# A change to a kernel

A Trainium2 kernel in Tile for eight cores. Each change is traced through the code before it is run; then its result is given, and at the end why.

## The inputs

From the reference program:

~~~python
D_MODEL = 1024
BATCH = 1
SEQ = 2048
DEPTH = 1
CONV_WIDTH = D_MODEL
CONV_KERNEL = 31
HEAD_DIM = 64
N_Q_HEADS = 16
N_KV_HEADS = 4
GROUP = N_Q_HEADS // N_KV_HEADS
ATTN_WIDTH = N_Q_HEADS * HEAD_DIM
KV_WIDTH = N_KV_HEADS * HEAD_DIM
WINDOW = 128
BLOCK = 128
ROPE_THETA = 10000.0
RMS_EPS = 1e-5
LN_EPS = 1e-5
N_BRANCHES = 2
SECTION_WIDTHS = (
    2 * CONV_WIDTH,
    CONV_WIDTH,
    ATTN_WIDTH,
    KV_WIDTH,
    KV_WIDTH,
    ATTN_WIDTH,
    N_BRANCHES * D_MODEL,
)
SPLIT_POINTS = tuple(int(v) for v in np.cumsum(SECTION_WIDTHS)[:-1])
IN_WIDTH = sum(SECTION_WIDTHS)
kernel_name = "hybrid_conformer_conv_swa_sink_gated_block"
_drawn_inputs = setup_float32
def setup_float32(seed: int = 0) -> dict:
    key = jax.random.key(0)
    ks = jax.random.split(key, 13)
    f32 = jnp.float32
    x = jax.random.normal(ks[0], (BATCH, SEQ, D_MODEL), f32)
    norm_g = 1.0 + 0.02 * jax.random.normal(ks[1], (DEPTH, D_MODEL), f32)
    w_in = jax.random.normal(ks[2], (DEPTH, D_MODEL, IN_WIDTH), f32) * D_MODEL ** -0.5
    conv_dw_w = jax.random.normal(ks[3], (DEPTH, CONV_KERNEL, CONV_WIDTH), f32) * CONV_KERNEL ** -0.5
    conv_dw_b = 0.02 * jax.random.normal(ks[4], (DEPTH, CONV_WIDTH), f32)
    conv_ln_g = 1.0 + 0.02 * jax.random.normal(ks[5], (DEPTH, CONV_WIDTH), f32)
    conv_ln_b = 0.02 * jax.random.normal(ks[6], (DEPTH, CONV_WIDTH), f32)
    w_conv_out = jax.random.normal(ks[7], (DEPTH, CONV_WIDTH, D_MODEL), f32) * CONV_WIDTH ** -0.5
    attn_sinks = 0.5 * jax.random.normal(ks[8], (DEPTH, N_Q_HEADS), f32)
    w_attn_out = jax.random.normal(ks[9], (DEPTH, ATTN_WIDTH, D_MODEL), f32) * ATTN_WIDTH ** -0.5
    w_out = jax.random.normal(ks[10], (DEPTH, D_MODEL, D_MODEL), f32) * D_MODEL ** -0.5
    final_norm_g = 1.0 + 0.02 * jax.random.normal(ks[11], (D_MODEL,), f32)
    return {"x": x, "norm_g": norm_g, "w_in": w_in, "conv_dw_w": conv_dw_w,
            "conv_dw_b": conv_dw_b, "conv_ln_g": conv_ln_g, "conv_ln_b": conv_ln_b,
            "w_conv_out": w_conv_out, "attn_sinks": attn_sinks, "w_attn_out": w_attn_out,
            "w_out": w_out, "final_norm_g": final_norm_g}
def setup_float32(seed=0):
    import zlib
    import numpy as np
    out = dict(_drawn_inputs(seed))
    spreads = {}
    factors = {'norm_g': 8.0,
     'conv_dw_b': 25.215,
     'conv_ln_g': 108.55,
     'conv_ln_b': 106.38,
     'attn_sinks': 200.0,
     'final_norm_g': 22.616}
    for name, (base, spread) in spreads.items():
        noise = np.random.default_rng([zlib.crc32(name.encode()), seed]).standard_normal(out[name].shape)
        drawn = base * np.exp(spread * noise) if base else spread * noise
        out[name] = __import__('jax').numpy.asarray(drawn.astype(out[name].dtype))
    for name, factor in factors.items():
        out[name] = (out[name] * factor).astype(out[name].dtype)
    return out
def setup_inputs():
    return {k: jnp.asarray(v).astype(jnp.bfloat16) for k, v in setup_float32(0).items()}
~~~

## The kernel

This version passes the check below. Lines that stand in the diff are not repeated here, as marked.

~~~python
# ... lines 1 to 7 stand in the diff
ACT = mybir.ActivationFunctionType
ALU = mybir.AluOpType
AX = mybir.AxisListType
P = 128
D = 1024
S = 2048
R = 256
KT = 8
HALO = 128
ROWS = R + HALO
# ... lines 18 to 23 stand in the diff
def _tables():
    pos = np.arange(-HALO, S, dtype=np.float32)
    inv = (10000.0 ** (-np.arange(0, 64, 2, dtype=np.float32) / 64)).astype(np.float32)
    ang = pos[None, :] * inv[:, None]
    cos = np.tile(np.cos(ang), (4, 1)).astype(np.float32)
    sin = np.tile(np.sin(ang), (4, 1)).astype(np.float32)
    perm = np.zeros((P, P), np.float32)
    for m in range(P):
        if m % 64 < 32:
            perm[m + 32, m] = -1.0
        else:
            perm[m - 32, m] = 1.0
    ident = np.eye(P, dtype=np.float32)
    q = np.arange(P)[:, None]
# ... lines 38 to 44 stand in the diff
    return cos, sin, consts, upper, core
def kernel(tc, ins, outs):
# ... lines 47 to 66 stand in the diff
        def psum(shape, dt=F32):
# ... lines 68 to 222 stand in the diff
                for j in range(4):
                    g = 4 * i + j
                    PE.matmul(pc[32 * j:32 * j + 32, :], lhsT=wc[:, g, tg, :],
# ... lines 226 to 289 stand in the diff
        for i in range(KT):
            PE.matmul(pm[:], lhsT=ones[:], rhs=cv[:, i, :], start=(i == 0), stop=(i == KT - 1))
        pe2 = psum([P, R])
        for i in range(KT):
            PE.matmul(pe2[:], lhsT=ones[:], rhs=cq[:, i, :], start=(i == 0), stop=(i == KT - 1))
        mu = cpool.tile([P, R], F32, name="mu")
        A.activation(out=mu[:], in_=pm[:], func=ACT.Copy)
        var = cpool.tile([P, R], F32, name="var")
        V.tensor_tensor(out=var[:], in0=mu[:], in1=mu[:], op=ALU.mult)
        V.tensor_tensor(out=var[:], in0=pe2[:], in1=var[:], op=ALU.subtract)
        V.tensor_scalar(out=var[:], in0=var[:], scalar1=0.0, scalar2=1e-5, op0=ALU.max, op1=ALU.add)
# ... lines 301 to 379 stand in the diff
~~~

## The check

Each version is built for the chip and then run in the instruction-level simulator with its race detector on. The run must end, and the outputs must be finite and agree with the reference within bounds. A version can fail by a data race, a semaphore race, a deadlock, NaN or inf, wrong values, a read of memory that it has not written, or a refusal by the build. The simulator fills memory that was never written with NaN and refuses most reads of bytes that still belong to an earlier tile. Tile gives a tile its slot at its first write; tiles of one tag take their slots in the order in which the code first writes them, while other ready work may be reordered; a deadlock over slots is found when the kernel is built.

## Change 1, to the kernel above

~~~diff
--- before.py
+++ after.py
@@ -1,7 +1,11 @@
+import contextlib
+import ml_dtypes
 import numpy as np
 import concourse.bass as bass
 import concourse.tile as tile
 from concourse import mybir
+from concourse.libnrt import PhysicalAddress, logical_to_physical_core_id
+from concourse.replica_groups import get_dma_mask_from_physical
 BF = mybir.dt.bfloat16
 F32 = mybir.dt.float32
 U32 = mybir.dt.uint32
@@ -18,6 +22,7 @@
 GL0 = 96
 GN = ROWS - GL0
 GPAD = 292
+HN = 286
 C_GATE, C_Q, C_K, C_V, C_AG, C_MC, C_MA = 2048, 3072, 4096, 4352, 4608, 5632, 6656
 def input_shard_spec():
     return {}
@@ -38,7 +43,7 @@
     j = np.arange(P)[None, :]
     upper = (j > q).astype(np.float32)
     m32 = (np.arange(P)[:, None] % 32 == np.arange(32)[None, :]).astype(np.float32) * 0.5
-    consts = np.concatenate([ident, perm, upper.T, 1.0 - upper.T, m32], axis=1)
+    consts = np.concatenate([ident, perm, upper.T, m32], axis=1).astype(ml_dtypes.bfloat16)
     core = np.zeros((8, P, 2), np.float32)
     core[1:, :, 0] = 1.0
     core[0, :, 1] = -1e30
@@ -47,20 +52,19 @@
     nc = tc.nc
     V, A, G, PE = nc.vector, nc.scalar, nc.gpsimd, nc.tensor
     cos_np, sin_np, consts_np, upper_np, core_np = _tables()
+    consts_d = nc.inline_tensor(consts_np, name="consts_tab")
     cos_d = nc.inline_tensor(cos_np, name="cos_tab")
     sin_d = nc.inline_tensor(sin_np, name="sin_tab")
-    consts_d = nc.inline_tensor(consts_np, name="consts_tab")
     upper_d = nc.inline_tensor(upper_np.astype(np.uint32), name="upper_tab")
     core_d = nc.inline_tensor(core_np, name="core_tab")
     x_d = ins["x"].rearrange("b s d -> (b s) d")
     w_in = ins["w_in"].rearrange("o (kt p) e -> p (o kt) e", p=P)
     out_d = outs[0].rearrange("b s d -> (b s) d")
-    import contextlib
     with contextlib.ExitStack() as es:
         cpool = es.enter_context(tc.tile_pool(name="const", bufs=1))
         apool = es.enter_context(tc.tile_pool(name="act", bufs=1))
-        wpool = es.enter_context(tc.tile_pool(name="w", bufs=5))
-        tpool = es.enter_context(tc.tile_pool(name="tmp", bufs=3))
+        tpool = es.enter_context(tc.tile_pool(name="tmp", bufs=2))
+        wpool = es.enter_context(tc.tile_pool(name="w", bufs=7))
         ps = es.enter_context(tc.tile_pool(name="ps", bufs=4, space=bass.MemoryType.PSUM))
         ps2 = es.enter_context(tc.tile_pool(name="ps2", bufs=4, space=bass.MemoryType.PSUM))
         dpool = es.enter_context(tc.tile_pool(name="dram", bufs=1, space=bass.MemoryType.DRAM))
@@ -68,155 +72,227 @@
             return ps.tile(shape, dt, name="mm", tag="mm")
         def psum2(shape, dt=F32):
             return ps2.tile(shape, dt, name="at", tag="at")
+        def ftmp(n=R, dt=F32):
+            return tpool.tile([P, n], dt, name="f", tag="f", bufs=6)
+        cb = cpool.tile([P, 3 * P + 32], BF, name="cb")
+        nc.scalar.dma_start(out=cb[:], in_=consts_d[:, :])
+        ident, perm, upT, m32 = cb[:, 0:P], cb[:, P:2 * P], cb[:, 2 * P:3 * P], cb[:, 3 * P:]
         pid = nc.sync.partition_id()
+        own = pid * R
         xt = apool.tile([P, 3, D], BF, name="xt")
-        own = pid * R
         nc.sync.dma_start(out=xt[:, 1, :], in_=x_d[bass.ds(own, P), :])
         nc.sync.dma_start(out=xt[:, 2, :], in_=x_d[bass.ds(own + P, P), :])
         halo0 = ((pid + 7) % 8) * R + P
         nc.sync.dma_start(out=xt[:, 0, :], in_=x_d[bass.ds(halo0, P), :])
         core_t = cpool.tile([P, 2], F32, name="core_t")
         nc.sync.dma_start(out=core_t[:], in_=core_d[bass.ds(pid, 1), :, :].rearrange("o p c -> p (o c)"))
-        cf = cpool.tile([P, 4 * P + 32], F32, name="cf")
-        nc.scalar.dma_start(out=cf[:], in_=consts_d[:, :])
-        cb = cpool.tile([P, 4 * P + 32], BF, name="cb")
-        V.tensor_copy(out=cb[:], in_=cf[:])
-        ident, perm, upT, loT, m32 = cb[:, 0:P], cb[:, P:2 * P], cb[:, 2 * P:3 * P], cb[:, 3 * P:4 * P], cb[:, 4 * P:]
-        gvec = cpool.tile([P, 5, KT], BF, name="gvec")
+        vrow = cpool.tile([32, P], BF, name="vrow")
         for i, nm in enumerate(["norm_g", "conv_dw_b", "conv_ln_g", "conv_ln_b"]):
-            nc.scalar.dma_start(out=gvec[:, i, :], in_=ins[nm].rearrange("o (t p) -> p (o t)", p=P),
-                                allow_slow_non_contiguous=True)
-        mhalf = cpool.tile([P, 1], F32, name="mhalf")
-        V.memset(mhalf[:], -0.5)
-        wt8 = cpool.tile([8, 32, 4, 32], BF, name="wt8")
+            G.dma_start(out=vrow[8 * i:8 * i + 8, :], in_=ins[nm].rearrange("o (t p) -> (o t) p", p=P))
+        wt8 = wpool.tile([8, 32, 4, 32], BF, name="wt8", tag="wch")
         V.memset(wt8[:], 0.0)
         dw = ins["conv_dw_w"].rearrange("o k c -> (o k) c")
         for s in range(4):
             n = 8 if s < 3 else 7
-            nc.scalar.dma_start(out=wt8[0:n, :, s, :], in_=dw[s:s + 4 * (n - 1) + 1:4, :].rearrange("t (g c) -> t g c", c=32))
-        chunk_cols = [0, 1024, 512, 1536, C_Q, C_K, C_Q + 512, C_GATE, C_GATE + 512, C_AG, C_AG + 512,
-                      C_MC, C_MC + 512, C_MA, C_MA + 512]
+            G.dma_start(out=wt8[0:n, :, s, :], in_=dw[s:s + 4 * (n - 1) + 1:4, :].rearrange("t (g c) -> t g c", c=32))
+        up_u = cpool.tile([P, P], U32, name="up_u")
+        G.dma_start(out=up_u[:], in_=upper_d[:, :])
+        skb = cpool.tile([P, 16], BF, name="skb")
+        G.dma_start(out=skb[:], in_=ins["attn_sinks"].broadcast_to([P, 16]))
         chunks = {}
-        def load_chunk(c0):
+        def load_chunk(c0, parts=1):
             t = wpool.tile([P, KT, 512], BF, name="wch", tag="wch")
-            nc.sync.dma_start(out=t[:], in_=w_in[:, :, c0:c0 + 512])
+            n = 512 // parts
             chunks[c0] = t
-        def wcol(c0, n=P):
-            b = c0 // 512 * 512
-            return chunks[b], c0 - b
-        for c0 in chunk_cols[:4]:
-            load_chunk(c0)
+            return [lambda i=i: nc.sync.dma_start(out=t[:, :, i * n:(i + 1) * n], in_=w_in[:, :, c0 + i * n:c0 + (i + 1) * n])
+                    for i in range(parts)]
+        lb, la = load_chunk(1024, 2), load_chunk(0, 2)
+        for i in range(2):
+            lb[i]()
+            la[i]()
+        for c0 in (1536, 512):
+            load_chunk(c0)[0]()
         ropet = cpool.tile([P, 2, ROWS], F32, name="ropet")
         nc.sync.dma_start(out=ropet[:, 0, :], in_=cos_d[:, bass.ds(own, ROWS)])
         nc.sync.dma_start(out=ropet[:, 1, :], in_=sin_d[:, bass.ds(own, ROWS)])
-        up_u = cpool.tile([P, P], U32, name="up_u")
-        nc.scalar.dma_start(out=up_u[:], in_=upper_d[:, :])
-        sink8 = cpool.tile([P, 16], BF, name="sinkb")
-        nc.scalar.dma_start(out=sink8[:], in_=ins["attn_sinks"].broadcast_to([P, 16]))
-        fg = cpool.tile([P, D], BF, name="fg")
-        nc.scalar.dma_start(out=fg[:], in_=ins["final_norm_g"].rearrange("(o d) -> o d", o=1).broadcast_to([P, D]))
-        sk = cpool.tile([P, 16], F32, name="sk")
-        V.tensor_copy(out=sk[:], in_=sink8[:])
+        mhalf = cpool.tile([P, 1], F32, name="mhalf")
+        V.memset(mhalf[:], -0.5)
+        ones = cpool.tile([P, P], BF, name="ones")
+        V.memset(ones[:], 1.0 / 1024)
+        vps = psum2([P, 32], BF)
+        PE.transpose(vps[:], vrow[:], ident[0:32, 0:32])
         gv = cpool.tile([P, 4, KT], F32, name="gv")
-        V.tensor_copy(out=gv[:], in_=gvec[:, 0:4, :])
+        V.tensor_copy(out=gv[:].rearrange("p a b -> p (a b)"), in_=vps[:])
         ng, bdw, lng, lnb = gv[:, 0, :], gv[:, 1, :], gv[:, 2, :], gv[:, 3, :]
-        hgb = cpool.tile([P, 2, KT], F32, name="hgb")
-        V.tensor_scalar(out=hgb[:], in0=gv[:, 2:4, :], scalar1=0.5, scalar2=None, op0=ALU.mult)
         hT = apool.tile([P, KT, ROWS], BF, name="hT")
         ss = cpool.tile([P, 3], F32, name="ss")
         for j in (1, 2, 0):
-            junk = tpool.tile([P, D], BF, name="junk", tag="junk")
+            junk = tpool.tile([P, D], BF, name="junk", tag="junk", bufs=1)
             A.activation(out=junk[:], in_=xt[:, j, :], func=ACT.Square, accum_out=ss[:, j:j + 1])
             rs = tpool.tile([P, 1], F32, name="rs", tag="rs")
             V.tensor_scalar(out=rs[:], in0=ss[:, j:j + 1], scalar1=1.0 / D, scalar2=1e-5, op0=ALU.mult, op1=ALU.add)
             G.tensor_tensor(out=rs[:], in0=rs[:], in1=mhalf[:], op=ALU.pow)
             if j == 0:
                 V.tensor_tensor(out=rs[:], in0=rs[:], in1=core_t[:, 0:1], op=ALU.mult)
-            xn = tpool.tile([P, D], BF, name="xn", tag="junk")
+            xn = tpool.tile([P, D], BF, name="xn", tag="xn")
             V.tensor_scalar(out=xn[:], in0=xt[:, j, :], scalar1=rs[:, 0:1], scalar2=None, op0=ALU.mult)
             tp = psum2([P, KT, P], BF)
             for k in range(KT):
                 PE.transpose(tp[:, k, :], xn[:, k * P:(k + 1) * P], ident)
-            V.tensor_tensor(out=hT[:, :, j * P:(j + 1) * P], in0=tp[:],
-                            in1=ng.unsqueeze(2).broadcast_to([P, KT, P]), op=ALU.mult)
+            for hf in range(2):
+                ks = slice(hf * 4, hf * 4 + 4)
+                V.tensor_tensor(out=hT[:, ks, j * P:(j + 1) * P], in0=tp[:, ks, :],
+                                in1=ng[:, ks].unsqueeze(2).broadcast_to([P, 4, P]), op=ALU.mult)
+        def proj(out, c0, r0, n):
+            w, o = chunks[c0 // 512 * 512], c0 % 512
+            for k in range(KT):
+                PE.matmul(out, lhsT=w[:, k, o:o + P], rhs=hT[:, k, r0:r0 + n], start=(k == 0), stop=(k == KT - 1))
+        hg = apool.tile([P, KT, GPAD], BF, name="hg")
+        G.memset(hg[:, :, GN:GPAD], 0.0)
+        hgd = dpool.tile([D, GPAD], BF, name="hgd")
+        hsh = apool.tile([P, 32, HN], BF, name="hsh", tag="hsh")
+        def glu_evac(i, pb, pa):
+            tb = ftmp(GN)
+            A.activation(out=tb[:], in_=pb[:], func=ACT.Tanh, scale=0.5)
+            V.scalar_tensor_tensor(out=hg[:, i, 0:GN], in0=tb[:], scalar=1.0, in1=pa[:], op0=ALU.add, op1=ALU.mult)
+        def glu_shift(half):
+            i0 = half * 4
+            G.dma_start(out=hgd[i0 * P:(i0 + 4) * P, :].rearrange("(t p) c -> p t c", p=P), in_=hg[:, i0:i0 + 4, :])
+            for s in range(4):
+                G.dma_start(out=hsh[32 * s:32 * s + 32, i0 * 4:i0 * 4 + 16, :],
+                            in_=hgd[i0 * P:(i0 + 4) * P, s:s + HN].rearrange("(g c) t -> c g t", c=32))
+        tiles = [(psum([P, GN]), psum([P, GN])) for _ in range(2)]
+        for (r0, n) in ((HALO, P), (2 * P, P), (GL0, 32)):
+            for i in range(2):
+                proj(tiles[i][0][:, r0 - GL0:r0 - GL0 + n], 1024 + i * P, r0, n)
+                proj(tiles[i][1][:, r0 - GL0:r0 - GL0 + n], i * P, r0, n)
+        for i in range(2):
+            glu_evac(i, *tiles[i])
+        for i in range(2, 8):
+            pb = psum([P, GN])
+            proj(pb[:], 1024 + i * P, GL0, GN)
+            pa = psum([P, GN])
+            proj(pa[:], i * P, GL0, GN)
+            glu_evac(i, pb, pa)
+            if i % 4 == 3:
+                glu_shift(i // 4)
         wsp = psum2([P, 32, 8], BF)
         for g in range(32):
             PE.transpose(wsp[:, g, :], wt8[:, g, :, :].rearrange("t s c -> t (s c)"), ident[0:8, 0:8])
         wsh = cpool.tile([P, 32, 8], BF, name="wsh")
         V.tensor_copy(out=wsh[:], in_=wsp[:])
-        wc = cpool.tile([P, 32, 8, 32], BF, name="wc")
-        for q in range(4):
-            G.tensor_tensor(out=wc[:, q * 8:q * 8 + 8].rearrange("p g t c -> p (g t) c"),
-                            in0=wsh[:, q * 8:q * 8 + 8].rearrange("p g t -> p (g t)").unsqueeze(2).broadcast_to([P, 64, 32]),
-                            in1=m32.unsqueeze(1).broadcast_to([P, 64, 32]), op=ALU.mult)
-        def proj(out, c0, r0, n):
-            w, o = wcol(c0)
-            for k in range(KT):
-                lhsT = w[:, k, o:o + P]
-                PE.matmul(out, lhsT=lhsT, rhs=hT[:, k, r0:r0 + n], start=(k == 0), stop=(k == KT - 1))
-        hg = apool.tile([P, KT, GPAD], BF, name="hg")
-        G.memset(hg[:, :, GN:GPAD], 0.0)
-        hgd = dpool.tile([D, GPAD], BF, name="hgd")
-        HN = 286
-        hsh = apool.tile([P, 32, HN], BF, name="hsh")
-        for half in range(2):
-            for ii in range(4):
-                i = half * 4 + ii
-                pb = psum([P, GN])
-                proj(pb[:], 1024 + i * P, GL0, GN)
-                pa = psum([P, GN])
-                proj(pa[:], i * P, GL0, GN)
-                tb = tpool.tile([P, GN], F32, name="tb", tag="f", bufs=8)
-                A.activation(out=tb[:], in_=pb[:], func=ACT.Tanh, scale=0.5)
-                V.scalar_tensor_tensor(out=hg[:, i, 0:GN], in0=tb[:], scalar=1.0, in1=pa[:], op0=ALU.add, op1=ALU.mult)
-            i0 = half * 4
-            nc.scalar.dma_start(out=hgd[i0 * P:(i0 + 4) * P, :].rearrange("(t p) c -> p t c", p=P), in_=hg[:, i0:i0 + 4, :])
-            for s in range(4):
-                nc.scalar.dma_start(out=hsh[32 * s:32 * s + 32, i0 * 4:i0 * 4 + 16, :],
-                                    in_=hgd[i0 * P:(i0 + 4) * P, s:s + HN].rearrange("(g c) t -> c g t", c=32))
-        for c0 in chunk_cols[4:]:
-            load_chunk(c0)
+        wc = apool.tile([P, 32, 8, 32], BF, name="wc", tag="wcb")
+        for q in range(8):
+            G.tensor_tensor(out=wc[:, q * 4:q * 4 + 4].rearrange("p g t c -> p (g t) c"),
+                            in0=wsh[:, q * 4:q * 4 + 4].rearrange("p g t -> p (g t)").unsqueeze(2).broadcast_to([P, 32, 32]),
+                            in1=m32.unsqueeze(1).broadcast_to([P, 32, 32]), op=ALU.mult)
+        for c0 in (C_K, C_Q, C_Q + 512, C_AG, C_AG + 512, C_GATE, C_GATE + 512, C_MC, C_MC + 512, C_MA, C_MA + 512):
+            load_chunk(c0)[0]()
+        sk = cpool.tile([P, 16], F32, name="sk")
+        V.tensor_copy(out=sk[:].rearrange("p (g h t) -> p g h t", g=4, h=2), in_=skb[:].rearrange("p (g t h) -> p g h t", g=4, h=2))
+        nsk = cpool.tile([P, 16], F32, name="nsk")
+        V.tensor_scalar(out=nsk[:], in0=sk[:], scalar1=-1.0, scalar2=None, op0=ALU.mult)
+        hgb = cpool.tile([P, 2, KT], F32, name="hgb")
+        V.tensor_scalar(out=hgb[:], in0=gv[:, 2:4, :], scalar1=0.5, scalar2=None, op0=ALU.mult)
+        fg = cpool.tile([P, D], BF, name="fg")
+        G.dma_start(out=fg[:], in_=ins["final_norm_g"].rearrange("(o d) -> o d", o=1).broadcast_to([P, D]))
         qr = apool.tile([P, 8, R], BF, name="qr")
         kr = apool.tile([P, 2, ROWS], BF, name="kr")
         kd = apool.tile([P, 4, ROWS], BF, name="kd")
+        vt = apool.tile([P, 3, 256], BF, name="vt")
+        vd = apool.tile([P, 2, 256], BF, name="vd")
         def rope(dst, pq, r0, n):
             qb = tpool.tile([P, n], BF, name="qb", tag="qb")
             A.activation(out=qb[:], in_=pq, func=ACT.Copy)
             pr = psum2([P, n])
             PE.matmul(pr[:], lhsT=perm, rhs=qb[:], start=True, stop=True)
-            t1 = tpool.tile([P, n], F32, name="t1", tag="f", bufs=8)
-            t2 = tpool.tile([P, n], F32, name="t2", tag="f", bufs=8)
+            t1, t2 = ftmp(n), ftmp(n)
             V.tensor_tensor(out=t1[:], in0=pq, in1=ropet[:, 0, r0:r0 + n], op=ALU.mult)
             V.tensor_tensor(out=t2[:], in0=pr[:], in1=ropet[:, 1, r0:r0 + n], op=ALU.mult)
             G.tensor_tensor(out=dst, in0=t1[:], in1=t2[:], op=ALU.add)
-        vt = apool.tile([P, 3, 256], BF, name="vt")
-        for kt in range(2):
-            if kt == 0:
-                for kk in range(2):
-                    pk = psum([P, ROWS])
-                    proj(pk[:], C_K + kk * P, 0, ROWS)
-                    rope(kr[:, kk, :], pk[:], 0, ROWS)
-                kdv = kd[:].rearrange("p (a b) t -> p a b t", b=2)
-                for b in range(2):
-                    for half in range(2):
-                        nc.scalar.dma_start(out=kdv[half * 64:half * 64 + 64, :, b, :], in_=kr[b * 64:b * 64 + 64, :, :])
-            for hh in range(4):
-                pq = psum([P, R])
-                proj(pq[:], C_Q + (kt * 4 + hh) * P, HALO, R)
-                rope(qr[:, kt * 4 + hh, :], pq[:], HALO, R)
+        for kk in range(2):
+            pk = psum([P, ROWS])
+            proj(pk[:], C_K + kk * P, 0, ROWS)
+            rope(kr[:, kk, :], pk[:], 0, ROWS)
+        kdv = kd[:].rearrange("p (a b) t -> p a b t", b=2)
+        for b in range(2):
+            for half in range(2):
+                nc.sync.dma_start(out=kdv[half * 64:half * 64 + 64, :, b, :], in_=kr[b * 64:b * 64 + 64, :, :])
+        for hh in range(8):
+            pq = psum([P, R])
+            proj(pq[:], C_Q + hh * P, HALO, R)
+            rope(qr[:, hh, :], pq[:], HALO, R)
         for j in range(3):
             pv = psum([P, 256])
-            w, o = wcol(C_V)
+            w, o = chunks[C_K], C_V - C_K
             for k in range(KT):
                 PE.matmul(pv[:], lhsT=hT[:, k, j * P:(j + 1) * P], rhs=w[:, k, o:o + 256], start=(k == 0), stop=(k == KT - 1))
             A.activation(out=vt[:, j, :], in_=pv[:], func=ACT.Copy, scale=2.0)
-        cv = apool.tile([P, KT, R], BF, name="cv")
-        cq = apool.tile([P, KT, R], BF, name="cq")
+        G.tensor_tensor(out=vd[:], in0=vt[:, 0:2, :], in1=vt[:, 1:3, :], op=ALU.subtract)
         sgc = apool.tile([P, KT, R], BF, name="sgc")
         sga = apool.tile([P, KT, R], BF, name="sga")
         oT = apool.tile([P, KT, R], BF, name="oT")
-        ones = cpool.tile([P, P], BF, name="ones")
-        V.memset(ones[:], 1.0 / 1024)
+        def gate(dst, c0):
+            pg = psum([P, R])
+            proj(pg[:], c0, HALO, R)
+            tg_ = ftmp()
+            A.activation(out=tg_[:], in_=pg[:], func=ACT.Tanh, scale=0.5)
+            V.scalar_tensor_tensor(out=dst, in0=tg_[:], scalar=1.0, in1=pg[:], op0=ALU.add, op1=ALU.mult)
+        for i in range(8):
+            gate(sga[:, i, :], C_AG + i * P)
+        def attn(rt, g):
+            sts = [psum2([P, 2, 256]), psum2([P, 2, 256])]
+            for t in range(2):
+                for half in range(2):
+                    lo = 64 * half
+                    PE.matmul(sts[half][:, t, :], lhsT=qr[lo:lo + 64, 2 * g + t, rt * P:(rt + 1) * P],
+                              rhs=kd[lo:lo + 64, g, rt * P:rt * P + 256], start=True, stop=True,
+                              skip_group_check=True)
+            mx = tpool.tile([P, 4], F32, name="mx", tag="mx")
+            for half in range(2):
+                st = sts[half]
+                if rt == 0:
+                    V.tensor_scalar(out=st[:, :, 0:P], in0=st[:, :, 0:P], scalar1=core_t[:, 1:2], scalar2=None, op0=ALU.add)
+                V.copy_predicated(out=st[:, :, P:256], mask=up_u[:].unsqueeze(1).broadcast_to([P, 2, P]), data=st[:, :, 0:P])
+                V.tensor_reduce(out=mx[:, half * 2:half * 2 + 2], in_=st[:, :, P:256], axis=AX.X, op=ALU.max)
+            nb = tpool.tile([P, 4], F32, name="nb", tag="nb")
+            V.scalar_tensor_tensor(out=nb[:], in0=mx[:], scalar=-0.125, in1=nsk[:, g * 4:g * 4 + 4], op0=ALU.mult, op1=ALU.min)
+            esk = tpool.tile([P, 4], F32, name="esk", tag="esk")
+            V.tensor_tensor(out=esk[:], in0=sk[:, g * 4:g * 4 + 4], in1=nb[:], op=ALU.add)
+            A.activation(out=esk[:], in_=esk[:], func=ACT.Exp)
+            pb = tpool.tile([P, 4, P], BF, name="pb", tag="pb")
+            dn = tpool.tile([P, 4], F32, name="dn", tag="dn")
+            for half in range(2):
+                for t in range(2):
+                    c = half * 2 + t
+                    A.activation(out=pb[:, c, :], in_=sts[half][:, t, P:256], func=ACT.Exp, scale=0.125,
+                                 bias=nb[:, c:c + 1], accum_out=dn[:, c:c + 1])
+            V.tensor_tensor(out=dn[:], in0=dn[:], in1=esk[:], op=ALU.add)
+            V.reciprocal(out=dn[:], in_=dn[:])
+            pn = tpool.tile([P, 4, P], BF, name="pn", tag="pn")
+            for c in range(4):
+                V.tensor_scalar(out=pn[:, c, :], in0=pb[:, c, :], scalar1=dn[:, c:c + 1], scalar2=None, op0=ALU.mult)
+            tp = psum2([P, 4, P], BF)
+            for h in range(4):
+                PE.transpose(tp[:, h, :], pn[:, h, :], ident)
+            pp = tpool.tile([P, 4, P], BF, name="pp", tag="pp")
+            pc = tpool.tile([P, 4, P], BF, name="pc", tag="pc")
+            V.tensor_tensor(out=pp[:], in0=tp[:], in1=upT.unsqueeze(1).broadcast_to([P, 4, P]), op=ALU.mult)
+            A.activation(out=pc[:], in_=tp[:], func=ACT.Copy)
+            po = psum2([P, 2, P])
+            for half in range(2):
+                lo = half * 64
+                PE.matmul(po[lo:lo + 64, :, :], lhsT=vd[:, rt, g * 64:g * 64 + 64], rhs=pp[:, 2 * half:2 * half + 2, :], start=True, stop=False)
+            for half in range(2):
+                lo = half * 64
+                PE.matmul(po[lo:lo + 64, :, :], lhsT=vt[:, rt + 1, g * 64:g * 64 + 64], rhs=pc[:, 2 * half:2 * half + 2, :], start=False, stop=True)
+            V.tensor_tensor(out=oT[:, g * 2:g * 2 + 2, rt * P:(rt + 1) * P], in0=po[:],
+                            in1=sga[:, g * 2:g * 2 + 2, rt * P:(rt + 1) * P], op=ALU.mult)
+        for rt in range(2):
+            for g in range(4):
+                attn(rt, g)
+        cv = apool.tile([P, KT, R], BF, name="cv")
+        cq = apool.tile([P, KT, R], BF, name="cq", tag="cq")
         def conv(i):
             pc = psum([P, R])
             for tg in range(8):
@@ -226,64 +302,6 @@
                               rhs=hsh[:, g, 2 + 4 * tg:2 + 4 * tg + R], start=(tg == 0), stop=(tg == 7))
             A.activation(out=cv[:, i, :], in_=pc[:], func=ACT.Identity, bias=bdw[:, i:i + 1])
             G.tensor_tensor(out=cq[:, i, :], in0=cv[:, i, :], in1=cv[:, i, :], op=ALU.mult)
-        def gate(dst, c0):
-            pg = psum([P, R])
-            proj(pg[:], c0, HALO, R)
-            tg_ = tpool.tile([P, R], F32, name="tg_", tag="f", bufs=8)
-            A.activation(out=tg_[:], in_=pg[:], func=ACT.Tanh, scale=0.5)
-            V.scalar_tensor_tensor(out=dst, in0=tg_[:], scalar=1.0, in1=pg[:], op0=ALU.add, op1=ALU.mult)
-        def attn_softmax(rt, g):
-            sts = [psum2([P, 2, 256]), psum2([P, 2, 256])]
-            for t in range(2):
-                for half in range(2):
-                    lo = 64 * half
-                    PE.matmul(sts[half][:, t, :], lhsT=qr[lo:lo + 64, 2 * g + t, rt * P:(rt + 1) * P],
-                              rhs=kd[lo:lo + 64, g, rt * P:rt * P + 256], start=True, stop=True,
-                              skip_group_check=True)
-            pn = tpool.tile([P, 2, 2, P], BF, name="pn", tag="pn", bufs=4)
-            for half in range(2):
-                st = sts[half]
-                if rt == 0:
-                    V.tensor_scalar(out=st[:, :, 0:P], in0=st[:, :, 0:P], scalar1=core_t[:, 1:2], scalar2=None, op0=ALU.add)
-                V.copy_predicated(out=st[:, :, P:256], mask=up_u[:].unsqueeze(1).broadcast_to([P, 2, P]), data=st[:, :, 0:P])
-                mx = tpool.tile([P, 2], F32, name="mx", tag="mx")
-                V.tensor_reduce(out=mx[:], in_=st[:, :, P:256], axis=AX.X, op=ALU.max)
-                skh = sk[:, g * 4:g * 4 + 4].rearrange("p (t h) -> p h t", h=2)[:, half, :]
-                nb = tpool.tile([P, 2], F32, name="nb", tag="nb")
-                V.scalar_tensor_tensor(out=nb[:], in0=mx[:], scalar=0.125, in1=skh, op0=ALU.mult, op1=ALU.max)
-                es_ = tpool.tile([P, 2], F32, name="es_", tag="es_")
-                V.tensor_tensor(out=es_[:], in0=skh, in1=nb[:], op=ALU.subtract)
-                A.activation(out=es_[:], in_=es_[:], func=ACT.Exp)
-                V.tensor_scalar(out=nb[:], in0=nb[:], scalar1=-1.0, scalar2=None, op0=ALU.mult)
-                pb = tpool.tile([P, 2, P], BF, name="pb", tag="pb", bufs=6)
-                dn = tpool.tile([P, 2], F32, name="dn", tag="dn", bufs=6)
-                for t in range(2):
-                    A.activation(out=pb[:, t, :], in_=st[:, t, P:256], func=ACT.Exp, scale=0.125,
-                                 bias=nb[:, t:t + 1], accum_out=dn[:, t:t + 1])
-                V.tensor_tensor(out=dn[:], in0=dn[:], in1=es_[:], op=ALU.add)
-                V.reciprocal(out=dn[:], in_=dn[:])
-                for t in range(2):
-                    V.tensor_scalar(out=pn[:, half, t, :], in0=pb[:, t, :], scalar1=dn[:, t:t + 1], scalar2=None, op0=ALU.mult)
-            return pn
-        def attn_pv(rt, g, pn):
-            po = psum2([P, 2, P])
-            tp = psum2([P, 4, P], BF)
-            for h in range(4):
-                PE.transpose(tp[:, h, :], pn[:, h // 2, h % 2, :], ident)
-            pp = tpool.tile([P, 4, P], BF, name="pp", tag="pp")
-            pc = tpool.tile([P, 4, P], BF, name="pc", tag="pc")
-            V.tensor_tensor(out=pp[:], in0=tp[:], in1=upT.unsqueeze(1).broadcast_to([P, 4, P]), op=ALU.mult)
-            V.tensor_tensor(out=pc[:], in0=tp[:], in1=loT.unsqueeze(1).broadcast_to([P, 4, P]), op=ALU.mult)
-            for half in range(2):
-                lo = half * 64
-                PE.matmul(po[lo:lo + 64, :, :], lhsT=vt[:, rt, g * 64:g * 64 + 64], rhs=pp[:, 2 * half:2 * half + 2, :], start=True, stop=False)
-            for half in range(2):
-                lo = half * 64
-                PE.matmul(po[lo:lo + 64, :, :], lhsT=vt[:, rt + 1, g * 64:g * 64 + 64], rhs=pc[:, 2 * half:2 * half + 2, :], start=False, stop=True)
-            V.tensor_tensor(out=oT[:, g * 2:g * 2 + 2, rt * P:(rt + 1) * P], in0=po[:],
-                            in1=sga[:, g * 2:g * 2 + 2, rt * P:(rt + 1) * P], op=ALU.mult)
-        for i in range(8):
-            gate(sgc[:, i, :], C_GATE + i * P)
         for i in range(8):
             conv(i)
         pm = psum([P, R])
@@ -301,79 +319,91 @@
         A.activation(out=var[:], in_=var[:], func=ACT.Sqrt)
         V.reciprocal(out=var[:], in_=var[:])
         for i in range(8):
-            gate(sga[:, i, :], C_AG + i * P)
+            gate(sgc[:, i, :], C_GATE + i * P)
         cT = apool.tile([P, KT, R], BF, name="cT")
         for i in range(KT):
-            d = tpool.tile([P, R], F32, name="d", tag="f", bufs=8)
+            d = ftmp()
             G.tensor_tensor(out=d[:], in0=cv[:, i, :], in1=mu[:], op=ALU.subtract)
-            e = tpool.tile([P, R], F32, name="e", tag="f", bufs=8)
+            e = ftmp()
             G.tensor_tensor(out=e[:], in0=d[:], in1=var[:], op=ALU.mult)
-            th = tpool.tile([P, R], F32, name="th", tag="f", bufs=8)
+            th = ftmp()
             A.activation(out=th[:], in_=e[:], func=ACT.Tanh, scale=hgb[:, 0, i:i + 1], bias=hgb[:, 1, i:i + 1])
-            c = tpool.tile([P, R], F32, name="c", tag="f", bufs=8)
+            c = ftmp()
             V.tensor_scalar(out=c[:], in0=e[:], scalar1=lng[:, i:i + 1], scalar2=lnb[:, i:i + 1], op0=ALU.mult, op1=ALU.add)
             u = tpool.tile([P, R], BF, name="u", tag="u")
             V.scalar_tensor_tensor(out=u[:], in0=th[:], scalar=1.0, in1=c[:], op0=ALU.add, op1=ALU.mult)
             V.tensor_tensor(out=cT[:, i, :], in0=u[:], in1=sgc[:, i, :], op=ALU.mult)
-        for rt in range(2):
-            for g in range(4):
-                attn_pv(rt, g, attn_softmax(rt, g))
         mg = apool.tile([P, 2, KT, R], BF, name="mg")
         for b, base in ((0, C_MC), (1, C_MA)):
             for i in range(8):
                 pg = psum([P, R])
                 proj(pg[:], base + i * P, HALO, R)
                 A.activation(out=mg[:, b, i, :], in_=pg[:], func=ACT.Tanh, scale=0.5)
-        def load_w(ap_fn):
+        def load_w(name, hf):
             t = wpool.tile([P, KT, 512], BF, name="wch", tag="wch")
-            ap_fn(t)
+            nc.sync.dma_start(out=t[:], in_=ins[name].rearrange("o (t p) e -> p (o t) e", p=P)[:, :, hf * 512:hf * 512 + 512])
             return t
-        wco = ins["w_conv_out"].rearrange("o (t p) e -> p (o t) e", p=P)
-        wao = ins["w_attn_out"].rearrange("o (t p) e -> p (o t) e", p=P)
-        wou = ins["w_out"].rearrange("o (t p) e -> p (o t) e", p=P)
-        wc_t, wa_t, wo_t = [], [], []
+        wc_t, wa_t = [], []
         for hf in range(2):
-            sl = slice(hf * 512, hf * 512 + 512)
-            wc_t.append(load_w(lambda t: nc.sync.dma_start(out=t[:], in_=wco[:, :, sl])))
-            wa_t.append(load_w(lambda t: nc.sync.dma_start(out=t[:], in_=wao[:, :, sl])))
-        for hf in range(2):
-            sl = slice(hf * 512, hf * 512 + 512)
-            wo_t.append(load_w(lambda t: nc.sync.dma_start(out=t[:], in_=wou[:, :, sl])))
-        mT = apool.tile([P, KT, R], BF, name="mT")
+            wa_t.append(load_w("w_attn_out", hf))
+            wc_t.append(load_w("w_conv_out", hf))
+        wo_t = [load_w("w_out", hf) for hf in range(2)]
+        mT = apool.tile([P, KT, R], BF, name="mT", tag="cq")
         for i in range(KT):
             o = (i % 4) * P
+            pz = psum([P, R])
+            for k in range(KT):
+                PE.matmul(pz[:], lhsT=wa_t[i // 4][:, k, o:o + P], rhs=oT[:, k, :], start=(k == 0), stop=(k == KT - 1))
             py = psum([P, R])
             for k in range(KT):
                 PE.matmul(py[:], lhsT=wc_t[i // 4][:, k, o:o + P], rhs=cT[:, k, :], start=(k == 0), stop=(k == KT - 1))
-            pz = psum([P, R])
-            for k in range(KT):
-                PE.matmul(pz[:], lhsT=wa_t[i // 4][:, k, o:o + P], rhs=oT[:, k, :], start=(k == 0), stop=(k == KT - 1))
-            y1 = tpool.tile([P, R], F32, name="y1", tag="f", bufs=8)
+            y2 = ftmp()
+            V.scalar_tensor_tensor(out=y2[:], in0=mg[:, 1, i, :], scalar=1.0, in1=pz[:], op0=ALU.add, op1=ALU.mult)
+            y1 = ftmp()
             V.scalar_tensor_tensor(out=y1[:], in0=mg[:, 0, i, :], scalar=1.0, in1=py[:], op0=ALU.add, op1=ALU.mult)
-            y2 = tpool.tile([P, R], F32, name="y2", tag="f", bufs=8)
-            V.scalar_tensor_tensor(out=y2[:], in0=mg[:, 1, i, :], scalar=1.0, in1=pz[:], op0=ALU.add, op1=ALU.mult)
-            G.tensor_tensor(out=mT[:, i, :], in0=y1[:], in1=y2[:], op=ALU.add)
+            (G if i < 6 else V).tensor_tensor(out=mT[:, i, :], in0=y1[:], in1=y2[:], op=ALU.add)
+        groups = [list(range(8))]
+        recvs = [apool.tile([P, 8, D], BF, name="recv0", tag="hsh"), apool.tile([P, 8, D], BF, name="recv1", tag="wcb")]
+        out_v = out_d.rearrange("(r t p) d -> t p r d", t=2, p=P)
+        mines = []
         for rt in range(2):
-            xo = tpool.tile([P, D], F32, name="xo", tag="xo", bufs=2)
+            xo = tpool.tile([P, D], F32, name="xo", tag="xo")
             s2 = tpool.tile([P, 2], F32, name="s2", tag="s2")
+            pos = [psum([P, 512]) for _ in range(2)]
+            for ks in (range(7), range(7, 8)):
+                for hf in range(2):
+                    for k in ks:
+                        PE.matmul(pos[hf][:], lhsT=mT[:, k, rt * P:(rt + 1) * P], rhs=wo_t[hf][:, k, :], start=(k == 0), stop=(k == KT - 1))
             for hf in range(2):
-                po = psum([P, 512])
-                for k in range(KT):
-                    PE.matmul(po[:], lhsT=mT[:, k, rt * P:(rt + 1) * P], rhs=wo_t[hf][:, k, :], start=(k == 0), stop=(k == KT - 1))
-                V.scalar_tensor_tensor(out=xo[:, hf * 512:hf * 512 + 512], in0=po[:], scalar=0.125,
-                                       in1=xt[:, 1 + rt, hf * 512:hf * 512 + 512], op0=ALU.mult, op1=ALU.add)
+                sl = slice(hf * 512, hf * 512 + 512)
+                V.scalar_tensor_tensor(out=xo[:, sl], in0=pos[hf][:], scalar=0.125,
+                                       in1=xt[:, 1 + rt, sl], op0=ALU.mult, op1=ALU.add)
                 jk = tpool.tile([P, 512], BF, name="jk", tag="jk")
-                A.activation(out=jk[:], in_=xo[:, hf * 512:hf * 512 + 512], func=ACT.Square, accum_out=s2[:, hf:hf + 1])
+                A.activation(out=jk[:], in_=xo[:, sl], func=ACT.Square, accum_out=s2[:, hf:hf + 1])
             rs = tpool.tile([P, 1], F32, name="rsf", tag="rsf")
             V.tensor_tensor(out=rs[:], in0=s2[:, 0:1], in1=s2[:, 1:2], op=ALU.add)
             V.tensor_scalar(out=rs[:], in0=rs[:], scalar1=1.0 / D, scalar2=1e-5, op0=ALU.mult, op1=ALU.add)
             G.tensor_tensor(out=rs[:], in0=rs[:], in1=mhalf[:], op=ALU.pow)
             mine = apool.tile([P, D], BF, name=f"mine{rt}")
             V.scalar_tensor_tensor(out=mine[:], in0=xo[:], scalar=rs[:, 0:1], in1=fg[:], op0=ALU.mult, op1=ALU.mult)
-            for hf in range(2):
-                every = wpool.tile([P, 8, 512], BF, name="every", tag="wch")
-                with tc.collective(replica_groups=[list(range(8))], shared_outs=[every[:]], sems=1) as cc:
-                    (recv,) = cc.sems
-                    cc.remote_dma_broadcast_einops(every[:], mine[:, hf * 512:hf * 512 + 512], remote_sem=recv, repeat="R p f -> S p R f")
-                    cc.wait_inc(recv, 16, acquire=[every[:]])
-                nc.sync.dma_start(out=out_d.rearrange("(r t p) d -> t p r d", t=2, p=P)[rt][:, :, hf * 512:hf * 512 + 512], in_=every[:])
+            mines.append(mine)
+        with tc.collective(replica_groups=groups, shared_outs=[r[:] for r in recvs], sems=2) as cc:
+            for arm in tc.SwitchCoreId([mybir.EngineType.Pool]):
+                rank = arm.logical % 8
+                base = arm.logical - rank
+                phys = [logical_to_physical_core_id(base + r, arm.node_id_4, trn_type="TRN2") for r in range(8)]
+                dst = PhysicalAddress.from_phys(phys[0])
+                masks = [get_dma_mask_from_physical(phys[r], phys[0]) for r in range(8)]
+                if rank == 0:
+                    cc.wait_entry_barrier(synchronizes=[recvs[0][:]])
+                    n = sum(bin(m).count("1") for m in masks[1:])
+                    for rt in range(2):
+                        cc.wait_inc(cc.sems[rt], n, acquire=[recvs[rt][:]])
+                else:
+                    for rt in range(2):
+                        cc.remote_dma(recvs[rt][:, rank, :], mines[rt][:], remote_sem=cc.sems[rt],
+                                      pid=dst.pnc, routing_id=dst.rid, dma_engine_mask=masks[rank])
+        with tc.If(pid == 0):
+            for rt in range(2):
+                nc.sync.dma_start(out=out_v[rt][:, 0, :], in_=mines[rt][:])
+                nc.sync.dma_start(out=out_v[rt][:, 1:8, :], in_=recvs[rt][:, 1:8, :])
~~~

### Trace

1. Hunks in order.
   - Imports and `HN = 286`. The constants become one bf16 table of 3*128+32 = 416 columns, without `1.0 - upper.T`.
   - Pools: `tmp` goes to 2 bufs and `w` to 7. `ftmp` is tag "f" with 6 bufs.
   - Setup: `vrow` plus a PE transpose replaces the strided `gvec` load. `wt8` moves into tag "wch". Chunk loads are split in two.
   - hT is evacuated in two halves. The first two GLU tiles are projected in three column pieces.
   - `wc` gets tag "wcb" and `hsh` gets tag "hsh". `kd` copies go to the sync queue.
   - Attention: `vd`, a reordered `sk`, a negated `nsk`, and four-wide statistics. It now stands before the convolution.
   - `mT` shares tag "cq". The output matmul is split into k 0..6 and k = 7.
   - The broadcast is replaced by sends to rank 0 into `recvs` (tags "hsh" and "wcb"). Only core 0 stores.

2. Constants. Columns 0:128, 128:256 and 256:384 are ident, perm and upT, and 384:416 is m32. All values are 0, ±1 or 0.5, exact in bf16. `vrow[8 * i:8 * i + 8, :]` fills all 32 rows for i = 0..3, so the transpose reads only written rows. Output column 8*i+t is `gv[:, i, t]`, as the names expect. Input, identity and `vps` are all bf16.

3. Tag "wch". `wt8` is 32*4*32*2 = 8192 bytes per partition, and a chunk is 8*512*2 = 8192. First writes run wt8, 1024, 0, 1536, 512, C_K, C_Q: seven slots. C_Q+512, AG, AG+512, GATE and GATE+512 then need the five earliest tiles, which GLU and the wt8 transposes release. Between them MC, MC+512 and MA wait for the two Q chunks and the K/V projections, and MA+512 waits for the first four AG gates. Could the `kd` copies behind these loads on sync close a cycle? K, V, Q and AG work reads `kr`, `hT` and chunks but never `kd`; `kd` is read first in `attn`, after the gates on PE. There is no cycle even with strict queue order. The six output-weight tiles replace AG+512 onward, all consumed before the output matmuls. The tag drains.

4. Chunk columns. C_K = 4096 = 8*512, so C_V - C_K = 256 is in range. i = 0..3 uses chunk 1024 and i = 4..7 uses 1536; the partner columns use 0 and 512. The split loads write 0:256 and 256:512, so every column is written.

5. GLU pieces. For r0 = 128, 256, 96 the columns are 32:160, 160:288 and 0:32, which cover GN = 288. Question: does a later `start` in the same bank harm an earlier piece? The PSUM page of the Trainium skill states that the first matmul of a group clears bits, not data. Each piece runs k = 0..7 with `start=(k == 0), stop=(k == KT - 1)` before the next piece in its bank, so no open sum is lost. Four tiles use the four "mm" banks, and both evacuations free them before i = 2.

6. Shift path. `hgd` receives all 292 columns, the last four from the memset. The largest shift reads 3:289. Conv reads at most 2+28+256 = 286 = HN. For i = 3 the groups are 0..15, for i = 7 they are 16..31. `wt8` row 7 for s = 3 keeps its memset zero. `wc` is written in eight pieces of four groups, 32*32 products each; the range is complete.

7. Attention algebra. Old: V_prev·(p·up) + V_cur·(p·lo). New: (V_prev − V_cur)·(p·up) + V_cur·p, the same since lo = 1 − up. `vd[:, rt]` is vt[rt] − vt[rt+1], and the second matmul uses vt[rt+1]. Head order: `sk` is stored as g, h, t from source g, t, h; `mx`, `pb` and `dn` use column half*2+t, matching. `nb` = min(−0.125·max, −sk) is minus the stable maximum, and sk + nb ≤ 0. Neither exponential overflows, and one of the two terms reaches about 1, so the reciprocal is safe.

8. Banks in `attn`. sts takes two ps2 banks, tp one, po one: four of four. The next group starts after its predecessors' readers, none of which depends on that group. po's halves write different quadrants, and each start precedes its accumulating pair. VectorE and ScalarE both read `tp`; dependencies on one tile are generated by the framework, which also serializes engine pairs on a bank.

9. Tag "f". The normalisation trips make d, e, th, c. Six slots hold one trip and the next d and e. d frees once e is written, e once th and c are written. th and c free at `u`. Nothing in a trip needs a later tile, so it advances. Rope holds two, and the final mixing holds two.

10. Space, in bytes per partition: const about 9984; act about 99776 (hsh 18304 and wc 16384 included, recvs 16384 each fitting inside); w 57344; tmp about 36800. The total is about 203900 against about 212800, leaving about 8.7 KiB. `mT` reuses `cq` after the `pe2` matmuls.

11. Output matmul. `pos[0]` and `pos[1]` are separate banks, so two open groups do not clear each other's bits. k = 0..6, then 7, completes each. The residual uses xt[:, 1+rt].

12. Sends. Rank 1 writes `recvs[0][:, 1, :]` and `recvs[1][:, 1, :]`, rank 7 column 7; slices are disjoint. Each rt has its own semaphore, so one send cannot meet the other's wait. Rank 0 waits for n = the sum of mask bit counts over ranks 1..7, which fits one increment per participating engine; the Trainium skill does not say what this remote call adds. Core 0 reads `recvs[rt][:, 1:8, :]` and takes slice 0 from `mines`, so the unwritten slice 0 is never read.

13. Early arrival. A fast sender could hit core 0's hsh or wc bytes while conv reads them. Both tiles are in `shared_outs`, and rank 0 calls `cc.wait_entry_barrier(synchronizes=[recvs[0][:]])`. Only recvs[0] is named there, whereas recvs[1] is tied by `shared_outs` and `acquire=[recvs[1][:]]`. Whether the barrier holds senders for both tiles is builder behaviour not printed; no printed line contradicts it.

14. Stores. Only core 0 writes out; the other seven leave their copies untouched. Which core's output is compared is not printed. The pieces t = 0, 1 with r = 0 and r = 1..7 cover all 2048 rows.

15. Weighing. No step yields a fault certain on every schedule. The riskiest access is the remote write into `recvs[1]` over `wc`'s slot, which the `shared_outs=[r[:] for r in recvs]` entry protocol should close. The increment count and the single-core store come next. The forecast is a pass, with a semaphore or data race in the collective as the main alternative.

Verdict before the run: it passes the check (chance of passing: 70 in 100).

### Result

The version passed the check.

## Why change 1 passed

A near version read memory that it had not written, or went out of bounds:

~~~text
concourse.bass_interp.WorkerFailure: Worker process crashed during simulation: 6 (exit code 1)
Worker 6 raised RuntimeError: Attempt to read data for sbuf tensor recv0_2067 (id: 246) accessed memory that's potentially conflicting with
- hsh_220 (line 153, id: 33)
~~~

From that version to this one:

~~~diff
--- before.py
+++ after.py
@@ -404,5 +404,6 @@
                         cc.remote_dma(recvs[rt][:, rank, :], mines[rt][:], remote_sem=cc.sems[rt],
                                       pid=dst.pnc, routing_id=dst.rid, dma_engine_mask=masks[rank])
-        for rt in range(2):
-            nc.sync.dma_start(out=out_v[rt][:, 0, :], in_=mines[rt][:])
-            nc.sync.dma_start(out=out_v[rt][:, 1:8, :], in_=recvs[rt][:, 1:8, :])
+        with tc.If(pid == 0):
+            for rt in range(2):
+                nc.sync.dma_start(out=out_v[rt][:, 0, :], in_=mines[rt][:])
+                nc.sync.dma_start(out=out_v[rt][:, 1:8, :], in_=recvs[rt][:, 1:8, :])
~~~

The riskiest access is the read of `recvs[rt][:, 1:8, :]`. All senders target one core: `dst = PhysicalAddress.from_phys(phys[0])`. So on ranks 1 to 7 nothing writes `recv0` or `recv1`, and the slots still hold the earlier tiles of tags "hsh" and "wcb". A read there is refused; that rule comes from the check's text and the message.

The line that keeps it right is `with tc.If(pid == 0):`, which confines the read to the core whose columns 1 to 7 were filled.

The near version differs only in lacking that line, so every core issued the store. Worker 6 stopped on reading `recv0` while the bytes belonged to `hsh`, exactly the tag that `recv0` takes over.

The wait could not have saved it. `cc.wait_inc` only declares a count; after the join a reader is held for the largest count of the arms, with the other arms padded up to it. That orders the read on ranks 1 to 7 but puts no data in their slots. On rank 0 the acquired counts hold the read until the sends have landed. Slice 0 comes from `mines`, so the unwritten column is not read.

On a chip. No chip run of this version is shown, and a pass in the simulator leaves that open.

The trace in hindsight. The forecast was right. Two sentences slip. Step 1's "Chunk loads are split in two" holds only for `load_chunk(1024, 2)` and `load_chunk(0, 2)`; the other chunks load whole. Step 3 says that the K, V, Q and AG work reads `kr`; the K work writes it through `rope`, and only the `kd` copies read it, which leaves the finding of no cycle standing. Step 12 came closest to deciding it: "Core 0 reads `recvs[rt][:, 1:8, :]`" and slice 0 is taken from `mines`. It did not ask what the same read would do on ranks 1 to 7, where no send lands; step 14 saw only which outputs those cores write, and step 15 ranked another access, the remote write over `wc`, as the riskiest. The guard's role was therefore noted but not reasoned out.

The pass settles, for the simulator, the doubts on the increment count (12), the barrier naming only `recvs[0]` (13) and the compared core (14), all of which rested on lines or behaviour not printed. The byte sums in step 10 recount to the same total.

To carry over. When a broadcast to all cores becomes sends to one core, check that every later read of the receive buffer runs only on that core: elsewhere the reused slot still holds the earlier tile, and an announced count fills nothing.
